# A change to a kernel

A Trainium2 kernel in Tile. Each change is traced through the code before it is run; then its result is given, and at the end why.

## The inputs

From the reference program:

~~~python
D_MODEL = 1024
BATCH = 1
SEQ = 512
DEPTH = 2
N_META = 16
BLOCK = 128
WINDOW = 128
ATT_HEADS = 8
ATT_KV_HEADS = 2
HEAD_DIM = 64
SSM_HEADS = 16
SSM_HEAD_DIM = 64
SSM_INNER = SSM_HEADS * SSM_HEAD_DIM
SSM_GROUPS = 2
SSM_STATE = 64
SSM_CONV = 4
CONF_DIM = D_MODEL
CONF_KERNEL = 31
D_FF = 4 * D_MODEL
EPS = 1e-6
LN_EPS = 1e-5
Q_W = ATT_HEADS * HEAD_DIM
KV_W = ATT_KV_HEADS * HEAD_DIM
BC_W = SSM_GROUPS * SSM_STATE
XBC_W = SSM_INNER + 2 * BC_W
S_Q = Q_W
S_K = S_Q + KV_W
S_V = S_K + KV_W
S_Z = S_V + SSM_INNER
S_XBC = S_Z + XBC_W
IN_W = S_XBC + SSM_HEADS
MIX_W = Q_W + SSM_INNER
N_EVEN = (DEPTH + 1) // 2
N_ODD = DEPTH // 2
FRONT_PAD = BLOCK - N_META
kernel_name = "hybrid_swa_ssd_conformer_trunk"
~~~

The reference program's inputs, by name, type and shape:

~~~text
x: float32 [1, 512, 1024]
meta_tokens: float32 [16, 1024]
mix_norm_even: float32 [1, 1024]
w_in: float32 [1, 1024, 3088]
ssm_conv_w: float32 [1, 4, 1280]
ssm_conv_b: float32 [1, 1280]
dt_bias: float32 [1, 16]
a_log: float32 [1, 16]
d_skip: float32 [1, 16]
ssm_norm_w: float32 [1, 1024]
q_norm: float32 [1, 64]
k_norm: float32 [1, 64]
sinks: float32 [1, 8]
w_out: float32 [1, 1536, 1024]
mix_norm_odd: float32 [1, 1024]
pw1_w: float32 [1, 1024, 2048]
pw1_b: float32 [1, 2048]
dw_w: float32 [1, 31, 1024]
dw_b: float32 [1, 1024]
ln_g: float32 [1, 1024]
ln_b: float32 [1, 1024]
pw2_w: float32 [1, 1024, 1024]
pw2_b: float32 [1, 1024]
mlp_norm: float32 [2, 1024]
w_up: float32 [2, 1024, 4096]
w_down: float32 [2, 4096, 1024]
~~~

## The kernel

This version passes the check below. Parts that the changes do not touch are left out, as marked.

~~~python
from collections import deque
from contextlib import ExitStack
import numpy as np
import concourse.bass as bass
import concourse.tile as tile
from concourse import mybir
from concourse._compat import with_exitstack
F32 = mybir.dt.float32
F32R = mybir.dt.float32r
BF16 = mybir.dt.bfloat16
AF = mybir.ActivationFunctionType
ALU = mybir.AluOpType
AX = mybir.AxisListType
D = 1024
KT = 8
NM = 16
SEQ = 512
T = SEQ + NM
DFF = 4096
HD = 64
TAPS = 31
NEG = -1e30
STREAM = ((0, 272), (272, 256))
BLOCKS = ((0, 1, 2), (3, 4))
def blk(c):
    return (0, NM) if c == 0 else (NM + 128 * (c - 1), 128)
_V = {}
# ... lines 28 to 33 left out
NV = _n
W_B, W_C, W_K, W_VV, W_Q, W_X, W_Z = 0, 1, 2, 3, 4, 8, 16
TABLE = {AF.Sqrt: 1, AF.Exp: 2, AF.Silu: 3, AF.Ln: 4, AF.Sigmoid: 5}
SEM = 70.0
URGENT = 0.5
LATE = 600.0
class Op:
    __slots__ = ("ways", "out", "inp", "lat", "late", "table", "dep")
    def __init__(self, ways, out, inp, lat=0.0, late=0.0, table=0):
        self.ways, self.out, self.inp, self.lat, self.late, self.table, self.dep = ways, out, inp, lat, late, table, 0.0
class Sched:
# ... lines 45 to 74 left out
    def depend(self, op):
        d = 0.0
        pe = op.ways[0][0] == "P"
        for ap in op.inp:
            d = max(d, self.part(ap)[0][0].max() + SEM)
        for ap in op.out:
            v, last = self.part(ap)
            d = max(d, last[0], v[1].max() + SEM)
            if not (pe or (op.ways[0][0] == "V" and ap.space == bass.MemoryType.PSUM)):
                d = max(d, v[0].max() + SEM)
        op.dep = d
    def start(self, op, way):
        e, ns, _, port = way[:4]
        t = max(op.dep, self.free[e])
        if port and e in "VG":
            t = max(t, self.port["G" if e == "V" else "V"])
        if e == "A" and op.table and op.table != self.table:
            ns += 1283
        return t, t + ns
# ... lines 94 to 116 left out
    def take(self, pool, shape, dtype, tag, bufs, name):
        slots = self.slots.setdefault((id(pool), tag), [])
        if len(slots) < bufs:
            slots.append([None, 0.0, f"{tag}_{len(slots)}", 0])
            slot = slots[-1]
        else:
            free = [x for x in slots if x[0] is None]
            if not free:
                return None
            slot = min(free, key=lambda x: x[1])
        t = pool.tile(list(shape), dtype, tag=slot[2], bufs=1, name=name)
        slot[0], slot[3] = t.tensor.name, 0
        n = 1
        for x in shape[1:]:
            n *= x
        self.mem[slot[0]] = (np.zeros((2, 4, n)), [slot[1]])
        self.home[slot[0]] = slot
        return t
    def drop(self, *tiles):
        for t in tiles:
            name = t.tensor.name
            slot = self.home.pop(name)
            slot[:2] = None, float(self.mem.pop(name)[0].max()) + SEM
    def spawn(self, gen, prio, name):
        self.threads.append([gen, prio, None, None, 0, name])
# ... lines 142 to 194 left out
    def run(self, until):
        while not until():
            self.step()
@with_exitstack
def trunk(ctx: ExitStack, tc: tile.TileContext, h0, vecs, cmat, atab, atab0, w_in, w_dt, w_out,
          w_up, w_dn, w_p1, w_p2, out):
    nc = tc.nc
    S = Sched()
    spawn, drop = S.spawn, S.drop
    uid = [0]
    def nm(p):
        uid[0] += 1
        return f"{p}{uid[0]}"
    def cols(ap):
        n = 1
        for x in ap.shape[1:]:
            n *= x
        return n
    sb = lambda ap: ap.space != bass.MemoryType.PSUM
    aps = lambda *xs: [x for x in xs if isinstance(x, bass.AP)]
    def TT(o, a, b, op, pool=False):
        n = cols(o)
        ways = [("V", 1.04 * n + 145, lambda: nc.vector.tensor_tensor(o, a, b, op=op), sb(a) and sb(b))]
        if pool:
            ways.append(("G", 2.17 * n + 170, lambda: nc.gpsimd.tensor_tensor(o, a, b, op=op), True))
        return Op(ways, [o], [a, b])
    def STT(o, a, s, b, op0, op1):
        return Op([("V", 1.04 * cols(o) + (145 if isinstance(s, float) else 206),
                    lambda: nc.vector.scalar_tensor_tensor(o, a, s, b, op0=op0, op1=op1), sb(a) and sb(b))],
                  [o], aps(a, s, b))
    def TS(o, a, s1, s2, op0, op1=None):
        kw = {} if op1 is None else {"op1": op1}
        fast = sb(o) and sb(a)
        return Op([("V", 0.52 * cols(o) + 210 if fast else 1.04 * cols(o) + 165,
                    lambda: nc.vector.tensor_scalar(o, a, s1, s2, op0=op0, **kw), fast)], [o], aps(a, s1, s2))
    def VEC(ns, fn, o, *inp, port=False):
        return Op([("V", ns, fn, port)], o if isinstance(o, list) else [o], list(inp))
    def ACT(o, a, f, scale=None, bias=None, accum=None):
        kw = {k: v for k, v in (("scale", scale), ("bias", bias), ("accum_out", accum)) if v is not None}
        ns = 0.836 * cols(o) + 192 + (95 if aps(scale, bias) else 0) + (200 if accum is not None else 0)
        return Op([("A", ns, lambda: nc.scalar.activation(o, a, f, **kw), False)], aps(o, accum), aps(a, scale, bias),
                  table=TABLE.get(f, 0))
    def CP(o, a):
        return Op([("A", 0.836 * cols(o) + 192, lambda: nc.scalar.copy(o, a), False)], [o], [a])
    def VCP(o, a):
        return Op([("V", 1.04 * cols(o) + 150, lambda: nc.vector.tensor_copy(o, a), sb(o) and sb(a))], [o], [a])
    def GCP(o, a):
        return Op([("G", 1.1 * cols(o) + 170, lambda: nc.gpsimd.tensor_copy(o, a), True)], [o], [a])
    def DMA(o, a, kb):
        return Op([("S", kb * 5.2, lambda: nc.sync.dma_start(o, a), False)], aps(o) if sb(o) and o.tensor.name in S.mem else [],
                  [a] if a.tensor.name in S.mem else [])
    def load(o, a, kb):
        S.part(o)
        return DMA(o, a, kb)
    def MM(ms, late=0.0):
        ns = 0.0
        for o, l, r, *_ in ms:
            n = cols(r)
            if r.dtype == F32R:
                ns += max(60.0, 0.4397 * n + 5.6)
            else:
                ns += max(214.0, 1.76 * n + 12) * (0.55 if l.shape[0] <= 64 or cols(l) <= 64 else 1.0)
        def go():
            for o, l, r, st, sp in ms:
                nc.tensor.matmul(o, lhsT=l, rhs=r, start=st, stop=sp)
        return Op([("P", ns, go, False)], [m[0] for m in ms], [x for m in ms for x in m[1:3]], lat=190.0, late=late)
    def TR(ts, late=LATE):
        def go():
            for o, a, i in ts:
                nc.tensor.transpose(o, a, i)
        return Op([("P", 100.0 * len(ts), go, False)], [t[0] for t in ts], [t[1] for t in ts], lat=190.0, late=late)
    def BM(*ms):
        return MM(ms, LATE)
    def take(pool, shape, dtype, tag, bufs, name=None):
        name = nm(name or tag)
        return lambda: S.take(pool, shape, dtype, tag, bufs, name)
    const = ctx.enter_context(tc.tile_pool(name="const", bufs=1))
    keep = ctx.enter_context(tc.tile_pool(name="keep", bufs=1))
    tmp = ctx.enter_context(tc.tile_pool(name="tmp", bufs=1))
    ps = ctx.enter_context(tc.tile_pool(name="ps", bufs=1, space=bass.MemoryType.PSUM))
    BANKS = {"mm": 3, "bg": 3, "at": 2}
    def bank(tag, name):
        return take(ps, [128, 512], F32, tag, BANKS[tag], name)
    wide = [0]
    def pmm(name):
        def f():
            t = bank("mm", name)()
            if t is None and sum(x[3] for x in S.slots.get((id(ps), "bg"), ()) if x[0]) < wide[0]:
                t = bank("bg", name)()
                if t is not None:
                    S.home[t.tensor.name][3] = 1
            return t
        return f
    wm = ctx.enter_context(tc.tile_pool(name="wm", bufs=1, side="right"))
    mx = ExitStack()
    mp = mx.enter_context(tc.tile_pool(name="mp", bufs=1, side="right"))
    mtx = ExitStack()
    mt = mtx.enter_context(tc.tile_pool(name="mt", bufs=1, side="right"))
    m1x = ExitStack()
    m1 = m1x.enter_context(tc.tile_pool(name="m1", bufs=1))
    SIZE = {"wm": 4, "wp": 8}
    POOLS = {"wm": (wm, 4, 4, 4)}
    vec = const.tile([128, NV], F32, name="vec")
    cm = const.tile([128, 394], F32, name="cm")
    ident, mle, ones = cm[:, 0:128], cm[:, 128:256], cm[:, 256:384]
    heads, pair = cm[:, 384:392], cm[:, 392:394]
    def V(name, i=0, n=1):
        return vec[:, _V[name] + i:_V[name] + i + n]
# ... lines 303 to 308 left out
    bias = [600.0]
    turn = deque(["wm"])
    def expect(srcs, tot, lead=0, cut=0):
        def pieces(src, k, end):
            while k < end:
                pool = turn[0]
                turn.rotate(-1)
                m = min(SIZE[pool], tot - k)
                plan.append((pool, src[:, k:k + m], m, None))
                uses.append(1)
                k += m
            return k
# ... lines 321 to 325 left out
    def expect_seven(pairs):
        for one, two in pairs:
            i = len(plan)
            half = lambda j, x: (j, 4 * x)
            plan.extend((("wp", one, 8, None), ("wp", two, 8, "raw"),
                         ("wm", (ALU.add, half(i + 1, 0), half(i + 1, 1)), 4, "sum"),
                         ("wm", (ALU.subtract, half(i, 0), half(i + 1, 0)), 4, "sum"),
                         ("wm", (ALU.subtract, half(i + 2, 0), half(i, 0)), 4, "sum"),
                         ("wm", (ALU.subtract, half(i, 1), half(i + 4, 0)), 4, "sum"),
                         ("wm", half(i + 1, 1), 4, "half")))
            uses.extend((4, 4, 2, 1, 2, 1, 1))
    uses = []
    def used_raw(*js):
        for j in js:
            uses[j] -= 1
            if not uses[j]:
                drop(raws.pop(j))
# ... lines 343 to 374 left out
    def source(i):
        j, x = plan[i][1] if plan[i][3] == "half" else (i, 0)
        return j, (lambda: raws[j][:, x:x + plan[i][2]])
# ... lines 378 to 414 left out
    def piece():
        i = at_piece[0]
        if plan[i][3] == "raw":
            i += 1
        at_piece[0] = i + 1
        yield lambda: i in ready
        hi, lo = ready.pop(i)
        return hi, lo, plan[i][2]
    def done_with(hi, lo):
        drop(hi, lo)
        used[0] += 1
    def products(p, pc, k0, ks, tot, x, w0=0, when=None, first=0):
        hi, lo, _ = pc
        xh, xl, c0, w = x
        for k in ks:
            if when is not None:
                yield lambda: when(k)
            yield MM([(p[:, :w], hi[:, k - k0], xh[:, k - w0, c0:c0 + w], k == first, False),
                      (p[:, :w], hi[:, k - k0], xl[:, k - w0, c0:c0 + w], False, False)])
        for k in ks:
            yield MM([(p[:, :w], lo[:, k - k0], xh[:, k - w0, c0:c0 + w], False, k == tot - 1)])
    def dense(name, nts, tot, xs, evac, lead=0, cut=0, when=None):
        nts = list(nts)
        held = []
# ... lines 439 to 477 left out
    def small(shape, tag, bufs=1):
        return tmp.tile(shape, F32, tag=tag, bufs=bufs, name=nm(tag))
    def rsqrt(r, t, v, then=None):
        yield ACT(t, v, AF.Sqrt)
        if then is not None:
            yield ACT(small([128, 1], "then"), ident[:, 0:1], then)
        yield VEC(6.2 * cols(r) + 150, lambda: nc.vector.reciprocal(r, t), r, t)
        yield TT(t, r, r, ALU.mult)
        yield TT(t, t, v, ALU.mult)
        yield TS(t, t, -0.5, 1.5, ALU.mult, ALU.add)
        yield TT(r, r, t, ALU.mult)
    rb = [keep.tile([128, 272], F32, name=f"rb{s}") for s in range(2)]
    acc = [keep.tile([128, 272], F32, name=f"acc{s}") for s in range(2)]
    def row_norm(s, a, blocks, eps, key, stay=False, then=None):
        nb = len(blocks)
        b0 = blk(blocks[0])[0]
# ... lines 494 to 510 left out
    def rank(c, r):
        return r if c < 3 else 2
    def par(gens, prio, name):
        left = [0]
        def run(g):
            yield from g
            left[0] -= 1
        for g in gens:
            left[0] += 1
            spawn(run(g), prio, name)
        yield lambda: left[0] == 0
    def after(*names):
        return lambda: all(n in done for n in names)
    def sumsq(a, x, first, begun, pool=False, at=None):
        n = x.shape[-1]
        if first:
            yield ACT(a[:, :n], x, AF.Square)
            begun.append(1)
        else:
            q = at if at is not None else (yield take(tmp, [128, 272], F32, "sqh", 2))
            yield ACT(q[:, :n], x, AF.Square)
            yield lambda: begun
            yield TT(a[:, :n], a[:, :n], q[:, :n], ALU.add, pool)
            if at is None:
                drop(q)
    def K(tag, dtype, name):
        return take(keep, [128, 8, 272], dtype, tag, 1, name)
# ... lines 538 to 540 left out
    xh = [mp.tile([128, 8, 272], F32R, name=f"xh{s}") for s in range(2)]
    xl = [mp.tile([128, 8, 272], F32R, name=f"xl{s}") for s in range(2)]
# ... lines 543 to 545 left out
        def one_(k):
            g = V("g_mix", k)
            hk = hin[s][:, k, :n]
            yield after(f"hin{s}{k}")
            yield ACT(xh[s][:, k, :n], hk, AF.Copy, scale=g)
            yield STT(xl[s][:, k, :n], hk, g, xh[s][:, k, :n].bitcast(F32), ALU.mult, ALU.subtract)
            entered[s].add(k)
        yield from par([one_(k) for k in range(8)], 2 * s, "enter")
# ... lines 554 to 556 left out
    rtok = mp.tile([128, 5], F32, name="rtok")
    def th_norm(s):
        n = STREAM[s][1]
        begun = []
        def one_(k):
            yield after(f"hin{s}{k}")
            yield from sumsq(acc[s], hin[s][:, k, :n], k == 0, begun)
        yield from par([one_(k) for k in range(8)], 1 + 2 * s, "norm")
        done.add(f"sq{s}")
        r = yield from row_norm(s, acc[s], BLOCKS[s], 1e-6, f"in{s}")
        done.add(f"rb{s}")
        yield VCP(rtok[:, BLOCKS[s][0]:BLOCKS[s][-1] + 1], r)
        done.add(f"rtok{s}")
    expa = const.tile([128, 16], F32, name="expa")
    dthl = m1.tile([128, 8, 32], F32R, name="dthl")
    mk = lambda name, w=16, dt=F32: mp.tile([128, 5, w], dt, name=name)
    dt, adt, ea, ew, dec = mk("dt"), mk("adt"), mk("ea"), mk("ew"), mk("dec", 8)
    adth, adtl = mk("adth", 16, F32R), mk("adtl", 16, F32R)
    mgtr = mp.tile([128, 128], F32R, name="mgtr")
    def scr(name):
        return take(m1, [128, T + 3], F32, "scr", 3, name)
    def scq(name, i, dtype=F32):
        return take(m1, [128, T], dtype, f"scq{i}", 1, name)
    def th_dt():
# ... lines 581 to 596 left out
        sml = lambda t, w=16: m1.tile([128, 5, w], F32, name=t)
# ... lines 598 to 610 left out
        yield ACT(e, e, AF.Exp, scale=-1.0)
# ... lines 612 to 633 left out
    bc = mp.tile([128, 2, T], F32, name="bc")
    kf = mp.tile([128, T], F32, name="kf")
    qf = mp.tile([128, 4, T], F32, name="qf")
    oh = mp.tile([128, 4, T], F32R, name="oh")
    ol = mp.tile([128, 4, T], F32R, name="ol")
    vtok = mp.tile([128, 5, 128], F32, name="vtok")
    def ev_in(n, ps_):
        yield after("rb0", "rb1")
        def scaled(d):
            for s in range(2):
                c0, w = STREAM[s]
                yield TT(d[:, c0:c0 + w], ps_[s][:, :w], rb[s][:, :w], ALU.mult)
                drop(ps_[s])
# ... lines 647 to 680 left out
    ORDER = [0, 1, *range(W_X, W_X + 4), 2, 3, 4, 5, *range(W_X + 4, W_X + 8), 6, 7, *range(16, 24)]
# ... lines 682 to 696 left out
    vspread = mt.tile([128, 4, 128], F32, name="vspread")
# ... lines 698 to 716 left out
    qns = mp.tile([128, 1], F32, name="qns")
    nsink = mp.tile([128, 8], F32, name="nsink")
    at = mp.tile([128, 8, 288], BF16, name="at")
    at0 = mp.tile([16, 8, 16], F32, name="at0")
# ... lines 721 to 739 left out
            def spread_back(i):
                q = yield bank("at", "qk_b")
                for c in BLOCKS[s]:
                    t0, w = blk(c)
                    yield BM(*((q[64 * j:64 * j + 64, t0 - c0:t0 - c0 + w], r[0:w, c, 2 * i + j:2 * i + j + 1].to_broadcast([w, 64]),
                                ident[0:w, 0:w], True, True) for j in range(2)))
                d = (kf if i == 0 else qf[:, i - 1])[:, c0:c0 + n]
                yield STT(d, d, V("kn") if i == 0 else qns, q[:, :n], ALU.mult, ALU.mult)
                drop(q)
# ... lines 749 to 752 left out
    def o_out(p, g, c):
        t0, w = blk(c)
        q0 = 64 * g
        pv = p[q0:q0 + 64, 0:4 * w].rearrange("p (i q) -> p i q", i=4)
        yield CP(oh[q0:q0 + 64, :, t0:t0 + w], pv)
        yield TT(ol[q0:q0 + 64, :, t0:t0 + w], pv, oh[q0:q0 + 64, :, t0:t0 + w].bitcast(F32), ALU.subtract)
    def att0():
# ... lines 760 to 766 left out
        m = mt.tile([16, 8], F32, name="a0m")
        e = mt.tile([16, 8], F32, name="a0e")
        d = mt.tile([16, 8], F32, name="a0d")
# ... lines 770 to 795 left out
    def att(c):
# ... lines 797 to 802 left out
        else:
            kc = mt.tile([128, 272], F32, tag="kc", bufs=1, name=nm("kc"))
# ... lines 805 to 813 left out
        m, e, d = ([mt.tile([128, 4], F32, tag=f"{tg}{g}", bufs=2, name=nm(tg)) for g in range(2)] for tg in ("am", "ae", "ad"))
        tab = lambda hh: at[:, hh, 144:288] if c == 1 else at[:, hh, 0:272]
        def ttr(p, g, i):
            return VEC(1.04 * nk + 230, lambda: nc.vector.tensor_tensor_reduce(
                Sx[g][:, i, :nk], p[:, :nk], tab(4 * g + i), 1.0, -1e30, op0=ALU.add, op1=ALU.max,
                accum_out=m[g][:, i:i + 1]), [Sx[g][:, i, :nk], m[g][:, i:i + 1]], p[:, :nk], tab(4 * g + i))
# ... lines 820 to 828 left out
        pm = mt.tile([128, 8, 16], F32, tag="pm", bufs=1, name=nm("pm"))
        def softmax(g):
# ... lines 831 to 837 left out
            yield VEC(150, lambda: nc.vector.reciprocal(d[g], d[g]), d[g], d[g])
            def scale(i):
                x = Sx[g][:, i, n0:n1]
                o = TS(x, x, d[g][:, i:i + 1], None, ALU.mult)
                o.ways += ACT(x, x, AF.Copy, scale=d[g][:, i:i + 1]).ways
                yield o
            def scale_m():
                yield TT(pm[:, 4 * g:4 * g + 4], Sx[g][:, :, m0:m0 + 16], d[g].unsqueeze(2).to_broadcast([128, 4, 16]), ALU.mult)
# ... lines 846 to 849 left out
        pmt = mt.tile([128, 128], F32, tag="pmt", bufs=1, name=nm("pmt"))
# ... lines 851 to 855 left out
            def turned(g):
                p = yield bank("at", "att_b")
                k0 = n0 + 128 * j
                yield TR([(p[:, i * 128:i * 128 + 128], Sx[g][:, i, k0:k0 + 128], ident) for i in range(4)])
                pts[g] = yield take(mt, [128, 512], F32, f"pt{g}", 1, "pt")
                yield CP(pts[g], p)
                drop(p)
# ... lines 863 to 874 left out
    def th_att():
        yield after("tables")
        spawn(att0(), 0.6, "att")
        for c in range(1, 5):
            if c == 3:
                yield after("qk1", "att2", "ssd2")
            spawn(att(c), rank(c, 0.6), "att")
            yield after(f"soft{c}")
    state = mp.tile([128, 512], F32, name="state")
    def ssd(c):
# ... lines 885 to 897 left out
        if c < 4:
            btok = yield take(mt, [128, 128], F32, "btok", 1, "btok")
            q = yield bank("bg", "ssd_b")
            yield TR([(q[:w, :128], bc[:, 0, t0:t0 + w], ident)])
            yield CP(btok[:w], q[:w, :128])
            drop(q)
        yield after("dt")
# ... lines 905 to 907 left out
        def inputs(g):
            yield after(f"x{g}")
            xdt[g] = yield take(mt, [128, 8, 64], F32, f"xdt{g}", 2, "xdt")
            q = yield bank("bg", "ssd_c")
            yield TR([(q[:w, k * 128:k * 128 + 128], xc[s][:, 4 * g + k, y0:y0 + w], ident) for k in range(4)])
            yield TT(xdt[g][:w], q[:w].rearrange("p (h d) -> p h d", h=8), bcast(dt, g), ALU.mult)
            drop(q)
            if c < 4:
                xw[g] = yield take(mt, [128, 8, 64], F32, f"xw{g}", 1, "xw")
                yield TT(xw[g][:w], xdt[g][:w], bcast(ew, g), ALU.mult, True)
# ... lines 918 to 943 left out
        def outcome(g):
            wt = [None, None]
            def decays(q4):
                h4 = 8 * g + 4 * q4
                wt[q4] = yield take(mt, [128, 4, 128], F32, "wt", 2, "wt")
                R = []
# ... lines 950 to 977 left out
            done.add(f"y{c}{g}")
        turned = [not c, not c]
        def turn(g):
            q = yield bank("bg", "ssd_h")
            yf = y[g].rearrange("p h d -> p (h d)")
            yield TR([(q[:, k * 128:k * 128 + w], yf[:w, k * 128:k * 128 + 128], ident[:w, :w]) for k in range(4)])
            drop(y[g])
            for k in range(4):
                x = xc[s][:, 4 * g + k, y0:y0 + w]
                yield STT(x, x, V("dskip", 4 * g + k), q[:, k * 128:k * 128 + w], ALU.mult, ALU.add)
            drop(q)
            turned[g] = True
        yield from par([turn(g) for g in range(2) if c] + [outcome(0), outcome(1)], rank(c, 0.5), "ssd")
        drop(cbm)
        done.add(f"ssd{c}")
    UR = lambda u: {0: 1.5, 2: 0.4}.get(u[0], 1)
    normed = [set(), set()]
    sh, sl = xh, xl
    def ssd_norm(s):
# ... lines 997 to 1000 left out
        def gated(c, g, a):
# ... lines 1002 to 1005 left out
            yield TT(x, x, z, ALU.mult, True)
            sq_ = yield take(mt, [128, 512], F32, f"pt{g}", 1, "sq")
            sq = sq_.rearrange("p (k t) -> p k t", k=4)[:, :, :w]
            yield ACT(sq, x, AF.Square)
            yield TT(sq[:, 0:2], sq[:, 0:2], sq[:, 2:4], ALU.add, True)
            yield TT(a[g][:, t0:t0 + w], sq[:, 0], sq[:, 1], ALU.add)
            drop(sq_)
            yield TT(x, x, V("ssmn", 4 * g, 4).unsqueeze(2).to_broadcast([128, 4, w]), ALU.mult, True)
        def unit(u, a):
# ... lines 1015 to 1021 left out
            v, r, t = (small([128, 4], f"rs_{x}sn{u[0]}")[:, :2 * nb] for x in "vrt")
            yield TS(v, p[:, :2 * nb], 1.0 / 512, 1e-6, ALU.mult, ALU.add)
            drop(p)
            yield from rsqrt(r, t, v)
# ... lines 1026 to 1029 left out
            def split_(g):
                x, xh_, xl_ = (part(u, g, t0, w) for u in (xc, sh, sl))
                yield TT(x, x, p[:, 256 * g:256 * g + w].unsqueeze(1).to_broadcast([128, 4, w]), ALU.mult)
                yield after("in")
                yield CP(xh_, x)
                yield TT(xl_, x, xh_.bitcast(F32), ALU.subtract, True)
                left[g] -= 1
                if not left[g]:
                    normed[s].update(range(4 * g, 4 * g + 4))
            yield from par([split_(g) for g in range(2)], UR(u), "ssd_norm")
# ... lines 1040 to 1043 left out
        yield from par([unit(u, a) for u in units], 1, "ssd_norm")
        drop(*a)
        done.add(f"norm{s}")
    def th_ssd():
        for c in range(5):
            if c == 3:
                yield after("norm0", "att2")
            spawn(ssd(c), rank(c, 0.5), "ssd")
            yield after(f"state{c}")
    def th_ssd_norm():
        for s in range(2):
            yield lambda: sz[s] is not None
            yield from ssd_norm(s)
    def tables():
        yield lambda: len(conv4) > 1
        for hh in range(8):
            raw = yield scr("atr")
            yield load(raw[:, :288], atab[:, hh], 144)
            yield CP(at[:, hh], raw[:, :288])
            drop(raw)
        yield load(at0, atab0, 8)
        done.add("tables")
    def load_h(s, k, n):
        c0, w = STREAM[s]
        yield load(hin[s][:, k:k + n, :w], h0[:, k:k + n, c0:c0 + w], 0.5 * n * w)
        for j in range(k, k + n):
            done.add(f"hin{s}{j}")
    def load_const():
        yield load(vec[:, 8:], vecs[:, 8:], 220)
        yield load(cm, cmat[:, 0:394], 197)
        raw = yield scr("mgt")
        yield load(raw[:, :128], cmat[:, 394:522], 64)
        yield VCP(mgtr, raw[:, :128])
        drop(raw)
        spawn(th_const(), 2, "const")
    def th_const():
        yield ACT(expa, V("alog", 0, 16), AF.Exp)
        yield TS(qns, V("qn"), HD ** -0.5, None, ALU.mult)
        yield TS(nsink, V("sink", 0, 8), -1.0, None, ALU.mult)
        done.add("const")
    def th_dtw():
        raw = yield scr("dtw")
        d = raw[:, :128].rearrange("p (k h) -> p k h", k=8)
        yield load(d, w_dt, 64)
        yield CP(dthl[:, :, 0:16], d)
        yield TT(dthl[:, :, 16:32], d, dthl[:, :, 0:16].bitcast(F32), ALU.subtract)
        drop(raw)
        done.add("dtw")
    def run_th(g, name):
        spawn(g, 2, name)
        yield lambda: True
    def pause(name):
        yield lambda: not any(th[5] == name for th in S.threads)
    def prep(cnt, s, xh_, xl_, g, key, blocks, eps=1e-6):
        def f(k, c0, n, p, other):
# ... lines 1099 to 1103 left out
            yield other(hp)
            yield ACT(x, hp, AF.Copy, scale=gk)
            yield STT(y, hp, gk, x.bitcast(F32), ALU.mult, ALU.subtract)
            cnt.add(k)
            yield CP(hk, hp)
            yield from sumsq(acc[s][:, xo:xo + n], hp, k == 0, begun, False, p[:, 256:512] if n == 256 else None)
            drop(p)
            cnt.add(("sq", k))
            if len(cnt) == 16:
                spawn(stats(), 0, "stats")
        begun = []
        def stats():
            c0 = blk(blocks[0])[0] - (STREAM[s][0] if key != "fn" else blk(blocks[0])[0])
            yield from row_norm(s, acc[s][:, c0:], blocks, eps, f"{key}{s}", False, AF.Sigmoid if key == "cn" else None)
            done.add(f"{key}{s}")
        return f
# ... lines 1120 to 1123 left out
    def next_inputs(s):
        drop(xc[s], sz[s])
        KHr[s] = yield K(f"kh{s}", F32R, f"nh{s}")
        KLr[s] = yield K(f"kl{s}", F32R, f"nl{s}")
    cnts = {}
    def has(key):
        return lambda k: k in cnts.setdefault(key, set())
    def out_proj(s, pr, early):
        c0, w = STREAM[s]
        X = ((oh, ol, c0, w), (sh[s], sl[s], 0, w))
        post = [None]
        def begin(n, p):
            hn = h[0][:, n, c0:c0 + w]
            hk = yield take(lt[0], [128, 272], F32, "ut", 2)
            yield load(hk[:, :w], h0[:, n, c0:c0 + w], 0.5 * w)
            yield CP(hn, p[:, :w])
            drop(p)
            yield TT(hn, hn, hk[:, :w], ALU.add, True)
            drop(hk)
            begun.add(n)
        def ev(n, p):
            if early:
                yield lambda: n in begun
                yield from add_and(post[0])(n, c0, w, p)
                return
            hk = yield take(lt[0], [128, 272], F32, "ut", 2)
            yield load(hk[:, :w], h0[:, n, c0:c0 + w], 0.5 * w)
            yield from post[0](n, c0, w, p, lambda u: TT(u, u, hk[:, :w], ALU.add))
            drop(hk)
        begun = set()
        for n in range(8 if early else 0):
            p = yield pmm(f"out{s}")
            pc = yield from piece()
            yield from products(p, pc, 0, range(4), 4, X[0])
            done_with(*pc[:2])
            spawn(begin(n, p), 3, f"out{s}ev")
        if not early:
            yield after(f"norm{s}")
        first = 4 if early else 0
        for n in range(8):
            p, k = (yield pmm(f"out{s}")), first
            while k < 12:
                pc = yield from piece()
                for a, b, x, w0, when in ((k, min(4, k + pc[2]), X[0], 0, None),
                                          (max(4, k), k + pc[2], X[1], 4, lambda k: k - 4 in normed[s])):
                    if a < b:
                        yield from products(p, pc, k, range(a, b), 12, x, w0, when, first)
                done_with(*pc[:2])
                k += pc[2]
            if n == 0:
                yield after(f"norm{s}")
                yield from next_inputs(s)
                post[0] = pr(s)
            spawn(ev(n, p), 0.5, f"out{s}ev")
    def mlp(layer, q, streams, lead=0, cut=4, dlead=0, dcut=6, late=None, last=None, inner=None):
        name = f"up{layer}{q}" + "".join("AB"[t[0]] for t in streams)
        late = q == 0 if late is None else late
        first, m = inner or (8 * q, 8)
        up = [set() for _ in streams]
        sums, raw = set(), {}
        def ev_up(n, i, p):
            s, _, _, xo, w, _, key, ah, al, _ = streams[i]
            j = n - first
            u = p[:, :w]
            if late:
                yield TS(u, u, 0.0, None, ALU.max)
            else:
                yield after(key)
                yield STT(u, u, 0.0, rb[s][:, :w], ALU.max, ALU.mult)
            if last:
                raw[s, j] = yield take(pool7[0], [128, 272], F32, "sq", 8)
                r = raw[s, j][:, :w]
                yield ACT(r, u, AF.Square)
                drop(p)
                sums.add((s, j))
                if s == 0 or j >= 4:
                    yield CP(ah[:, j, :w], r)
                    yield TT(al[:, j, :w], r, ah[:, j, :w].bitcast(F32), ALU.subtract)
                    up[i].add(j)
                return
            yield ACT(u, u, AF.Square)
            yield CP(ah[:, j, :w], u)
            yield TT(al[:, j, :w], u, ah[:, j, :w].bitcast(F32), ALU.subtract)
            drop(p)
            up[i].add(j)
        def ev_dn(n, i, p):
            s, _, _, _, w, c0, key, _, _, post = streams[i]
            if late:
                r2 = acc[s][:, :w]
                yield after(key)
                if (key, 1) not in done:
                    done.add((key, 1))
                    yield TT(r2, rb[s][:, :w], rb[s][:, :w], ALU.mult)
                    done.add((key, 2))
                yield after((key, 2))
                yield TT(p[:, :w], p[:, :w], r2, ALU.mult)
            yield from post(n, c0, w, p)
        nts = [first + j for j in (SEVEN if last else range(m))]
        if last:
            summed = [set() for _ in range(4)]
            flat.clear()
            for t, x in (("U", TAPS - 1 + T), ("Y", T)):
                flat.append((yield take(pool7[0], [128, 8 * x], F32R, t, 1)))
            for k in range(4):
                spawn(sums_of(k, streams[0][4], sums, raw, up, summed), 1, name + "sum")
        yield from dense(name, nts, 8, [t[1:5] for t in streams], ev_up, lead, cut, [has(t[6]) for t in streams])
        name = name.replace("up", "dn")
        if last:
            yield from seven(name, streams, up, summed, last)
        else:
            yield from dense(name, range(8), m, [(t[7], t[8], 0, t[4]) for t in streams], ev_dn,
                             dlead, dcut, [(lambda k, u=u: k in u) for u in up])
    SEVEN = (0, 4, 1, 5, 2, 6, 3, 7)
    flat = []
    pool7 = []
    def slot(t, j, k, w=256):
        if t in (2, 4):
            return flat[0][:, 1088 * k + 544 * (t // 4) + 272 * j:][:, :w]
        return flat[1][:, 1024 * k + 512 * (t // 3) + 256 * j:][:, :w]
    def sums_of(k, w, there, raw, up, summed):
# ... lines 1244 to 1257 left out
        for i, t in ((1, x1), (3, y1), (2, y2), (4, x2)):
            n = w if i in (2, 4) else 256
            hi, lo = slot(i, 0, k, n), slot(i, 1, k, n)
            yield CP(hi, t[:, :n])
            yield TT(lo, t[:, :n], hi.bitcast(F32), ALU.subtract, True)
            drop(t)
            summed[i - 1].add(k)
    def seven(name, streams, up, summed, part):
        w = streams[0][4]
        (ah, al), (bh, bl) = (t[7:9] for t in streams)
        ca, cb = (t[5] for t in streams)
        ops = {"X1": (lambda k: ah[:, k, :w], lambda k: al[:, k, :w], lambda k: k in up[0], w),
               "X2": (lambda k: ah[:, k + 4, :w], lambda k: al[:, k + 4, :w], lambda k: k + 4 in up[0], w),
# ... lines 1271 to 1275 left out
        def sbank():
            t = pmm(name)()
            return t if t is not None else bank("at", name)()
        def product(p, hi, lo, x, first, last_, ks=range(4)):
            xh_, xl_, when, n = ops[x]
            for k in ks:
                yield lambda: when(k)
                yield MM([(p[:, :n], hi[:, k], xh_(k), first and k == 0, False),
                          (p[:, :n], hi[:, k], xl_(k), False, False)])
            for k in ks:
                yield MM([(p[:, :n], lo[:, k], xh_(k), False, last_ and k == 3)])
        def ev(n, b, at):
            m1 = yield take(pool7[0], [128, 272], F32, "sq", 8)
            u = yield take(pool7[0], [128, 272], F32, "sq", 8)
            u7 = yield take(pool7[0], [128, 272], F32, "sq", 8)
            yield lambda: "M1" in at
            yield CP(m1[:, :w], b[0][:, :w])
            at.add("m1")
            yield lambda: "M6" in at
            yield TT(u[:, :w], m1[:, :w], b[3][:, :w], ALU.add)
            drop(b[3])
            yield TT(u7[:, :256], u[:, :256], b[2][:, 0:256], ALU.add)
            drop(b[2])
            if w > 256:
                yield VCP(u7[:, 256:w], u[:, 256:w])
            yield TT(u[:, :256], u[:, :256], b[1][:, 0:256], ALU.add)
            left = [2]
            def end(*ts):
                for t in ts:
                    drop(t)
            def last_of(t):
                left[0] -= 1
                if not left[0]:
                    drop(t)
            def p11():
                yield from part(n, ca, w, m1[:, :w], lambda: b[0][:, :w], ALU.add, lambda: "M2" in at)
                end(m1, b[0])
            def p22():
                yield from part(n + 1, cb, 256, u7[:, :256], lambda: b[1][:, 0:256], ALU.add, lambda: "M5" in at)
                at.add("22")
                last_of(u7)
            def p12():
                yield from part(n, cb, 256, u[:, :256], lambda: b[1][:, 256:512], ALU.add, lambda: "M3" in at)
                yield lambda: "22" in at
                end(u, b[1])
            def p21():
                yield from part(n + 1, ca, w, u7[:, :w], lambda: b[4][:, :w], ALU.subtract, lambda: "M4" in at)
                end(b[4])
                last_of(u7)
            for g in (p22(), p11(), p12(), p21()):
                spawn(g, 0.5, name + "ev")
        for n in range(0, 8, 2):
# ... lines 1328 to 1334 left out
            for ks in ((0, 1, 2), (3,)) if n == 0 else (range(4),):
                for i, (t, m, pc) in enumerate(terms):
                    if pc is None:
                        b.append((yield sbank))
                        pc = yield from piece()
# ... lines 1340 to 1359 left out
        drop(*flat)
    def add_h(n, c0, w, p):
        hn = h[0][:, n, c0:c0 + w]
        yield TT(hn, p[:, :w], hn, ALU.add)
        drop(p)
    def add_part(n, c0, w, x, y, op, when):
        hn = h[0][:, n, c0:c0 + w]
        yield TT(hn, hn, x, ALU.add, True)
        yield when
        yield TT(hn, hn, y(), op)
    def add_and(post):
        def f(n, c0, w, p):
            yield from post(n, c0, w, p, lambda u: TT(u, u, h[0][:, n, c0:c0 + w], ALU.add))
        return f
    def plan_mlp(layer, q, lead=0, cut=4, dlead=0, dcut=6, last=False, inner=None):
        first, m = inner or (8 * q, 8)
        expect([w_up[layer, first + j] for j in (SEVEN if last else range(m))], 8, lead, cut)
        if last:
            expect_seven([[w_dn[layer, n + i, :, first:first + 8] for i in range(2)] for n in range(0, 8, 2)])
        else:
            expect([w_dn[layer, n, :, first:first + m] for n in range(8)], m, dlead, dcut)
    def warm():
        z = at.rearrange("p h k -> p (h k)")[:, 0:512]
        yield VEC(300, lambda: nc.vector.memset(z, 0.0), z)
        p = yield bank("at", "warm")
        for _ in range(11):
            yield Op([("P", 430, lambda: nc.tensor.matmul(p, lhsT=z[:, 0:128], rhs=z, start=True, stop=True), False)], [p], [z])
        drop(p)
    def main():
# ... lines 1389 to 1405 left out
        X = [(xh[s], xl[s], 0, STREAM[s][1]) for s in range(2)]
        lead = []
        for n in range(2):
            p = yield bank("mm", "in")
            pcs = []
            for k in (0, 4):
                pcs.append((yield from piece()))
                yield from products(p, pcs[-1], k, range(k, k + 4), 8, X[0], 0, lambda k: k in entered[0])
            lead.append((p, pcs))
        for n in range(2):
            p, pcs = lead[n]
            q = yield bank("at", "in")
            for k, pc in zip((0, 4), pcs):
# ... lines 1419 to 1438 left out
        hp = ctx.enter_context(tc.tile_pool(name="hp", bufs=1))
        h[0] = hp.tile([128, 8, T], F32, name="h")
        lt[0] = ctx.enter_context(tc.tile_pool(name="lt", bufs=1))
# ... lines 1442 to 1444 left out
        A = [(0, KHr[0], KLr[0], 0, STREAM[0][1], STREAM[0][0], "nx0"), None]
        a0 = (xh[0], xl[0])
        yield from mlp(0, 0, [(*A[0], *a0, add_h)], 2, 4, 2, 4)
        yield from mlp(0, 1, [(*A[0], *a0, add_h)], 0, 0, 2, 4)
        yield after("norm1", "att4")
        for x in ("ssd", "att", "ssd_norm"):
            yield from pause(x)
        mtx.close()
        wp = ctx.enter_context(tc.tile_pool(name="wp", bufs=1))
# ... lines 1454 to 1456 left out
        expect([w_out[n] for n in range(8)], 12)
        plan_mlp(0, 2, 0, 0, 2, 3, inner=(16, 4))
        plan_mlp(0, 3, last=True)
        plan_mlp(0, 2, 0, 0, 2, 3, inner=(20, 4))
        expect([w_p1[n] for n in range(16)], 8, 4, 6)
        for q in range(3):
# ... lines 1463 to 1468 left out
        for q in range(3):
            plan_mlp(1, q, 2 if q == 0 else 0, 6, 2)
        plan_mlp(1, 3, last=True)
        over.append(True)
        wide[0] = 1
        yield from out_proj(1, pr, False)
        A[1] = (1, KHr[1], KLr[1], 0, STREAM[1][1], STREAM[1][0], "nx1")
        yield from pause("dn01Aev")
        yield from pause("out1ev")
        mx.close()
        lp = ctx.enter_context(tc.tile_pool(name="lp", bufs=1))
        AH = [[lp.tile([128, 8, 272], F32R, name=f"a{'hl'[j]}{s}") for j in range(2)] for s in range(2)]
        cc = [cnts.setdefault(f"cn{s}", set()) for s in range(2)]
        prc = [add_and(prep(cc[s], s, KHr[s], KLr[s], "g_odd", "cn", BLOCKS[s])) for s in range(2)]
        hasU = [set(), set()]
        def th_conv(s):
            c0 = NM if s == 0 else STREAM[s][0]
            n = 256
            for k4 in (0, 4):
                p = []
                for i in range(2):
                    p.append((yield bank("at", "conv")))
                for j in range(TAPS):
                    for i in range(4):
                        k = k4 + i
                        yield lambda: k in hasU[s]
                        u = U[:, k, c0 + j:c0 + j + n]
                        o = p[i // 2][:, n * (i % 2):n * (i % 2) + n]
                        if j == 0:
                            yield TS(o, u, V("dww", k * TAPS), V("dwb", k), ALU.mult, ALU.add)
                        else:
                            yield STT(Y[:, k, c0:c0 + n] if j == TAPS - 1 else o, u, V("dww", k * TAPS + j), o,
                                      ALU.mult, ALU.add)
                drop(*p)
                done.add(f"conv{s}{k4}")
        def pw1(s, lead):
            c0, n = STREAM[s]
            sgs = {}
            def ev(i, _, p):
                yield after(f"cn{s}")
                t = p[:, :n]
                yield TT(t, t, rb[s][:, :n], ALU.mult)
                k = i // 2
                if i % 2 == 0:
                    sg = yield take(lp, [128, 272], F32, "sg", 2)
                    yield ACT(sg[:, :n], t, AF.Sigmoid, bias=V("pb1", 8 + k))
                    drop(p)
                    sgs[k] = sg
                else:
                    yield lambda: k in sgs
                    yield STT(U[:, k, TAPS - 1 + c0:TAPS - 1 + c0 + n], t, V("pb1", k), sgs[k][:, :n],
                              ALU.add, ALU.mult)
                    drop(p, sgs[k])
                    hasU[s].add(k)
            yield from dense(f"pw1{s}", range(16), 8, [(KHr[s], KLr[s], 0, n)], ev, lead, 6, [has(f"cn{s}")])
        def th_ln(s, dh, dl, guard):
            c0 = NM if s == 0 else STREAM[s][0]
            n = 256
            blocks = (1, 2) if s == 0 else (3, 4)
            yk = lambda k: Y[:, k, c0:c0 + n]
            p = yield bank("bg", "ln")
            for k in range(8):
                yield after(f"conv{s}{k // 4 * 4}")
                yield BM((p[:, :n], ones, yk(k), k == 0, k == 7))
            halves = []
            def places(p, *at):
                halves[:] = [p[:, i:i + n] for i in at]
            def place():
                return lambda: [halves.pop()] if halves else None
            q = yield bank("bg", "lnq")
            places(q, 0, n)
            halves.append(p[:, n:2 * n])
            a = yield take(lp, [128, 256], F32, "lna", 1)
            begun = []
            def centred(k):
                yield STT(yk(k), p[:, :n], -1.0 / D, yk(k), ALU.mult, ALU.add)
                if k:
                    u, = yield place()
                    yield from sumsq(a, yk(k), False, begun, False, u)
                    halves.append(u)
                else:
                    yield from sumsq(a, yk(k), True, begun)
            yield from par([centred(k) for k in range(8)], 1, "ln_")
            drop(p, q)
            r = yield from row_norm(s, a, blocks, 1e-5, f"ln{s}", True)
            drop(a)
            yield guard
            q = yield bank("bg", "lnq")
            places(q, 0, n)
            halves.append(r[:, n:2 * n])
            def split_(k):
                u, = yield place()
                yield STT(yk(k), yk(k), V("lng", k), r[:, :n], ALU.mult, ALU.mult)
                yield ACT(u, yk(k), AF.Silu, bias=V("lnb", k))
                yield CP(dh[:, k, :n], u)
                yield TT(dl[:, k, :n], u, dh[:, k, :n].bitcast(F32), ALU.subtract)
                halves.append(u)
                cnts.setdefault(f"ln{s}", set()).add(k)
            yield from par([split_(k) for k in range(8)], 1, "ln_")
            drop(r, q)
        def pw2(s, dh, dl, post):
            c0 = NM if s == 0 else STREAM[s][0]
            def ev(n, _, p):
                yield from post(n, c0, 256, p, lambda u: STT(u, u, V("pb2", n), h[0][:, n, c0:c0 + 256], ALU.add, ALU.add))
            yield from dense(f"pw2{s}", range(8), 8, [(dh, dl, 0, 256)], ev, 0, 0, [has(f"ln{s}")])
            done.add(f"pw2{s}")
        yield from mlp(0, 2, [(*A[0], *AH[0], add_h)], 0, 0, 2, 3, inner=(16, 4))
        wide[0] = 2
        bias[0] = 600.0
        pool7.append(lp)
        yield from mlp(0, 3, [(*A[0], *AH[0], None), (*A[1], *AH[1], None)], last=add_part)
        wide[0] = 1
        yield from mlp(0, 2, [(*A[0], *AH[0], prc[0])], 0, 0, 2, 3, inner=(20, 4))
        U = yield take(lp, [128, 8, TAPS - 1 + T], F32, "U", 1)
        Y = yield take(lp, [128, 8, T], F32, "Y", 1)
        yield Op([("G", 400, lambda: nc.gpsimd.memset(U[:, :, 0:TAPS - 1], 0.0), True)], [U[:, :, 0:TAPS - 1]], [])
        spawn(th_conv(0), 3, "conv")
        bias[0] = 3000.0
        yield from pw1(0, 4)
        spawn(th_ln(0, KHr[0], KLr[0], lambda: len(hasU[0]) == 8), 1, "ln")
        for q in range(3):
            yield from mlp(0, q, [(*A[1], *AH[1], add_h if q < 2 else prc[1])], 0, 0, 2, late=False)
        spawn(th_conv(1), 3, "conv")
        yield from pw1(1, 4)
        yield from pause("ln")
        fc = [cnts.setdefault(f"fn{s}", set()) for s in range(2)]
        prf = [prep(fc[s], s, KHr[1 - s], KLr[1 - s], "g_mlp1", "fn", (1, 2) if s == 0 else (3, 4)) for s in range(2)]
        spawn(th_ln(1, *AH[1], lambda: True), 1, "ln")
        yield from pw2(0, KHr[0], KLr[0], prf[0])
        F = [(s, KHr[1 - s], KLr[1 - s], 0, 256, (NM, STREAM[1][0])[s], f"fn{s}") for s in range(2)]
        def fin_part(n, c0, w, x, y, op, when):
            hn = h[0][:, n, c0:c0 + w]
            yield TT(hn, hn, x, ALU.add, True)
            yield when
            o = yield take(lt[0], [128, 272], F32, "ut", 2)
            yield TT(o[:, :w], hn, y(), op)
            yield DMA(out[n * 128:n * 128 + 128, c0 - NM:c0 - NM + w], o[:, :w], 128)
            drop(o)
        for q in range(3):
            yield from mlp(1, q, [(*F[0], *AH[0], add_h)], 2 if q == 0 else 0, 6, 2)
        yield from pause("ln")
        drop(U, Y)
        bias[0] = 0.0
        yield from pw2(1, *AH[1], prf[1])
        for q in range(3):
            yield from mlp(1, q, [(*F[1], *AH[1], add_h)], 2 if q == 0 else 0, 6, 2)
        wide[0] = 2
        bias[0] = 600.0
        yield from mlp(1, 3, [(*F[0], *AH[0], None), (*F[1], *AH[1], None)], last=fin_part)
    with tc.manual_schedule():
        nc.sync.dma_start(vec[:, 0:8], vecs[:, 0:8])
        S.part(vec)[0][0][:, :8] = 2500.0
        for g, p, n in ((main(), 5, "main"), (th_load(), 0, "load"), (th_cast(), 1, "cast"), (th_sum(), 1, "sum"),
                        (th_low(), lambda: 1 if split[0] - used[0] < 3 else 4, "low")):
            spawn(g, p, n)
        while S.threads:
            S.step()
def _tiles(w):
    K, N = w.shape
    return w.reshape(K // 128, 128, N // 128, 128).transpose(2, 1, 0, 3)
def _consts():
    import numpy as np
    i = np.arange(128)
    cm = np.zeros((128, 522), np.float32)
# ... lines 1633 to 1650 left out
def kernel(**inputs):
# ... lines 1652 to 1661 left out
    parts = {
# ... lines 1663 to 1666 left out
        "qn": np.tile(a["q_norm"][0], 2)[:, None], "kn": np.tile(a["k_norm"][0], 2)[:, None],
        "pb1": col(a["pw1_b"][0]),
        "dww": a["dw_w"][0].reshape(TAPS, 8, 128).transpose(2, 1, 0).reshape(128, 8 * TAPS),
        "dwb": col(a["dw_b"][0]), "lng": col(a["ln_g"][0]), "lnb": col(a["ln_b"][0]), "pb2": col(a["pw2_b"][0]),
        "dtb": rep(a["dt_bias"][0]), "alog": rep(a["a_log"][0]), "sink": rep(a["sinks"][0]),
    }
# ... lines 1673 to 1684 left out
    w_p2 = _tiles(a["pw2_w"][0])
    nc = _bacc.Bacc("TRN2", target_bir_lowering=False, num_devices=1)
    arrays, args = {}, []
    for name, v in (("h0", h0), ("vecs", vecs), ("cmat", cm), ("atab", tab), ("atab0", tab0), ("w_in", w_in),
# ... lines 1689 to 1691 left out
        args.append(nc.dram_tensor(f"in_{name}", v.shape, mybir.dt.from_np(v.dtype), kind="ExternalInput").ap())
    o = nc.dram_tensor("out_t", (D, SEQ), F32, kind="ExternalOutput").ap()
# ... lines 1694 to 1698 left out
~~~

## The check

Each version is built for the chip and then run in the instruction-level simulator with its race detector on. The run must end, and the outputs must be finite and agree with the reference within bounds. A version can fail by a data race, a semaphore race, a deadlock, NaN or inf, wrong values, a read of memory that it has not written, or a refusal by the build. The simulator fills memory that was never written with NaN and refuses most reads of bytes that still belong to an earlier tile. Tile gives a tile its slot at its first write; tiles of one tag take their slots in the order in which the code first writes them, while other ready work may be reordered; a deadlock over slots is found when the kernel is built. The race detector takes semaphore waits and drains, with what follows from them, as order. Queue order serves between TensorE's matmuls and transposes, except in the row-tile case below; on another engine it does not order a compute instruction's write after an earlier compute instruction's read, whatever the distance. It also counts as data races, when nothing orders them, two engines on one PSUM bank and 32-partition quadrant, reads included; two matmuls from different row tiles of one tiling mode into one bank and quadrant; and two Pool instructions in which different Q7 cores both read or both write the same 16 partitions, the cores being counted from each operand's start partition. A wait on an engine's compute instruction covers its earlier compute instructions. Most reads of SBUF or PSUM bytes last written under another tensor's name are refused, padding included.

## Change 1, to the kernel above

~~~diff
--- before.py
+++ after.py
@@ -1175,7 +1175,7 @@
                 yield from next_inputs(s)
                 post[0] = pr(s)
             spawn(ev(n, p), 0.5, f"out{s}ev")
-    def mlp(layer, q, streams, lead=0, cut=4, dlead=0, dcut=6, late=None, last=None, inner=None):
+    def mlp(layer, q, streams, lead=0, cut=4, dlead=0, dcut=6, late=None, last=None, inner=None, tot=None):
         name = f"up{layer}{q}" + "".join("AB"[t[0]] for t in streams)
         late = q == 0 if late is None else late
         first, m = inner or (8 * q, 8)
@@ -1186,7 +1186,7 @@
             j = n - first
             u = p[:, :w]
             if late:
-                yield TS(u, u, 0.0, None, ALU.max)
+                yield ACT(u, u, AF.Relu)
             else:
                 yield after(key)
                 yield STT(u, u, 0.0, rb[s][:, :w], ALU.max, ALU.mult)
@@ -1209,6 +1209,14 @@
         def ev_dn(n, i, p):
             s, _, _, _, w, c0, key, _, _, post = streams[i]
             if late:
+                if tot is not None and late != "last":
+                    if late == "first":
+                        tot[n] = yield take(pool7[0], [128, 272], F32, "sq", 8)
+                        yield CP(tot[n][:, :w], p[:, :w])
+                    else:
+                        yield TT(tot[n][:, :w], tot[n][:, :w], p[:, :w], ALU.add)
+                    drop(p)
+                    return
                 r2 = acc[s][:, :w]
                 yield after(key)
                 if (key, 1) not in done:
@@ -1216,6 +1224,9 @@
                     yield TT(r2, rb[s][:, :w], rb[s][:, :w], ALU.mult)
                     done.add((key, 2))
                 yield after((key, 2))
+                if tot is not None:
+                    yield TT(p[:, :w], tot[n][:, :w], p[:, :w], ALU.add)
+                    drop(tot.pop(n))
                 yield TT(p[:, :w], p[:, :w], r2, ALU.mult)
             yield from post(n, c0, w, p)
         nts = [first + j for j in (SEVEN if last else range(m))]
@@ -1495,7 +1506,7 @@
                         u = U[:, k, c0 + j:c0 + j + n]
                         o = p[i // 2][:, n * (i % 2):n * (i % 2) + n]
                         if j == 0:
-                            yield TS(o, u, V("dww", k * TAPS), V("dwb", k), ALU.mult, ALU.add)
+                            yield ACT(o, u, AF.Identity, scale=V("dww", k * TAPS), bias=V("dwb", k))
                         else:
                             yield STT(Y[:, k, c0:c0 + n] if j == TAPS - 1 else o, u, V("dww", k * TAPS + j), o,
                                       ALU.mult, ALU.add)
@@ -1586,8 +1597,10 @@
         bias[0] = 3000.0
         yield from pw1(0, 4)
         spawn(th_ln(0, KHr[0], KLr[0], lambda: len(hasU[0]) == 8), 1, "ln")
+        tot = {}
+        when = ("first", "next", "last")
         for q in range(3):
-            yield from mlp(0, q, [(*A[1], *AH[1], add_h if q < 2 else prc[1])], 0, 0, 2, late=False)
+            yield from mlp(0, q, [(*A[1], *AH[1], prc[1])], 0, 0, 2, late=when[q], tot=tot)
         spawn(th_conv(1), 3, "conv")
         yield from pw1(1, 4)
         yield from pause("ln")
@@ -1605,7 +1618,7 @@
             yield DMA(out[n * 128:n * 128 + 128, c0 - NM:c0 - NM + w], o[:, :w], 128)
             drop(o)
         for q in range(3):
-            yield from mlp(1, q, [(*F[0], *AH[0], add_h)], 2 if q == 0 else 0, 6, 2)
+            yield from mlp(1, q, [(*F[0], *AH[0], add_h)], 2 if q == 0 else 0, 6, 2, late=when[q], tot=tot)
         yield from pause("ln")
         drop(U, Y)
         bias[0] = 0.0
~~~

### Trace

1. The diff, hunk by hunk.
   - `mlp` gains `tot=None`.
   - `ev_up`, late branch: the in-place clamp of PSUM `u` moves from `TS ... ALU.max` to `ACT(u, u, AF.Relu)`.
   - `ev_dn`: with `tot` and a `late` other than "last", the product goes to `tot[n]`, a `[128, 272]` F32 tile of tag "sq" (8 slots, pool `lp`), or is added to it. `p` is dropped and the generator returns.
   - `ev_dn`, "last": `tot[n]` is added into `p` before the multiply by `r2 = acc[s][:, :w]`.
   - `th_conv`: tap 0 becomes an ACT Identity with pointer scale and bias, written to a PSUM half bank.
   - Layer 0, stream 1, quarters 0..2: `late=when[q]`, `tot=tot`, post `prc[1]`.
   - Layer 1, stream 0, quarters 0..2: `late=when[q]`, `tot=tot`, post `add_h`.

2. Is Relu legal and equal here? `u` is fp32 PSUM. The PSUM page allows 4-byte PSUM writes by ScalarE and the ScalarE page lists relu in every table set, so `TABLE.get` giving 0 is right. The value is max(u, 0), as before. The next `ACT(u, u, AF.Square)` reads it on the same engine under a Tile dependency. Nothing fails here.

3. Does the new conv tap compute the same thing? It gives `dww*u + dwb`, the old expression, and both pointers are `[128, 1]` fp32 slices of `vec`. For `i` = 0, 1 the halves 0:256 and 256:512 of one bank are written by ACT, while the first taps on V may touch the other half. The skill's PSUM page makes such a pair a collision if it is unordered; Tile orders any same-bank pair of two engines within a tensor. Tap j = 1 reads `o` after the ACT write by that tracking. The scheduler's `depend` also counts both operands. This hunk holds.

4. Are there enough "sq" slots? Earlier "sq" users are `raw` (the tiles that `sums_of` works on), `m1`, `u` and `u7`, inside `mlp(0, 3, last=...)`. Part of `sums_of` is left out, so its drops are only partly visible; the printed ones release their tiles. `seven` ends in `drop(*flat)`, with its later lines omitted. In quarter 0, n = 0..7 takes eight slots. In quarter 1 nothing is taken. In quarter 2 `drop(tot.pop(n))` returns them one by one. `th_conv`, `pw1` and `th_ln` use "sg", "lna" and banks, but not "sq". Layer 1 starts with an empty dict, takes eight again and frees them before `mlp(1, 3, last=...)` needs them. The slots already exist, so no SBUF growth is visible.

5. Does `tot[n]` exist when read? "first" sets it through the take, then `CP` writes `:w`, w = 256. "next" reaches n only after eight up tiles of the following quarter and their down products. Reads cover `:w` only, so no unwritten column is read. `TT(p, tot, p, add)` has one PSUM and one SBUF input, within the single-PSUM-input rule.

6. Is the algebra right? Old: sum of W·(relu(u)·rb)². New: (sum of W·relu(u)²)·rb². These are equal because rb depends on the token column only. It requires `r2` to hold rb² for every n = 0..7 of the last quarter.

7. Who writes `acc[1]` in that interval? In layer 0, "last", key "nx1":
   - n = 0: `("nx1", 1)` is not in `done`, since the other stream 1 call was the `last=` one. So `TT(r2, rb[1], rb[1], mult)` puts rb² in `acc[1][:, :256]`, and then `p` is multiplied by it.
   - Next comes `yield from post(n, c0, w, p)` with post `prc[1] = add_and(prep(cc[1], 1, ...))`.
   - `prep`'s `f` ends in `sumsq(acc[s][:, xo:xo + n], hp, k == 0, begun, ...)`, s = 1. The line that sets `xo` is left out. With k = 0 `sumsq` issues `ACT(a[:, :n], x, AF.Square)`.
   
   So `acc[1]` now holds hp₀² instead of rb². With n = 256 and a 272-column tile, any `xo` from 0 to 16 overlaps nearly all of `r2`.

8. Is `r2` rebuilt for n = 1? `if (key, 1) not in done` is false from then on, and `after((key, 2))` is already satisfied. The code then runs `TT(p[:, :w], p[:, :w], r2, ALU.mult)` on `acc[1]` as it stands. Could all eight multiplies issue before the first Square? One n needs 8 k-tiles × 3 matmuls × about 118 ns = 2.8 µs of TensorE time. n = 0's chain of about seven operations, each near 0.4 µs, ends after roughly 3.5 µs. So n = 1 may or may not escape, but n = 2 (about 3.5 µs, since with `dlead` = 2 the first two n end close together) and a middle one, n = 4 (about 9 µs), likely come after the Square. At n = 7 `acc[1]` holds several summed squares. Banks do not allow postponing either: each `p` must pass through its own `ev_dn` to be dropped.

9. Might this be a race instead? `acc[1]` is one named tile, and Tile orders each write and read in issue order. The accesses are therefore ordered, and the contents are wrong. No wait is missing and no byte is unwritten.

10. Did the earlier version avoid the meeting? It had `late=False` for these quarters, and `late` calls elsewhere carried `add_h`, which leaves `acc` alone. The clash is new.

11. The same question for layer 1, stream 0: "last" uses `add_h`, and `acc[0]` is last used by the "fn0" statistics, which `after(key)` follows. `prf[1]` works on `acc[1]`. That half is sound.

12. How large is the error? For most n, the contribution of three quarters of layer 0's MLP on stream 1 is multiplied by elementwise squares of the residual instead of a per-token 1/mean-square. The sum of squares for "cn1" is also fed by those wrong values, and any late multiply or add order mixes them further. Because each wrong hp re-enters `acc[1]`, the values may grow from n to n. Whether they overflow to inf depends on weight scales in lines not printed and on how many tiles lag. A finite but wrong result is certain at least for the middle tiles.

13. Weighing. Relu, Identity, slots, the order of `tot` and operand legality all close. The certain fault is that `acc[1]` serves as both `r2` and the running sum of squares in layer 0's last quarter. The forecast is finite wrong values for tokens of stream 1, with overflow as the lesser possibility.

Verdict before the run: it gives wrong values (chance of passing: 4 in 100).

### Result

The version produced NaN or inf.

~~~text
NonfiniteError: dt.float32@dn02B1720_10071_set:[[512, 128], [1, 256]]_acted has 21221 nonfinite elements, 64.7613525390625%
~~~

## Trying a fix

Steps 7 and 8 found this fault: `acc[1]` is both `r2` and the sum of squares. The tile `dn02B1720` is a stream 1 down product of quarter 2; 21221 of its 32768 elements, 64.76 percent, overflowed. The repair reads `rb[s]` twice and keeps `acc` out of it.

~~~diff
--- before.py
+++ after.py
@@ -1218,14 +1218,16 @@
                     drop(p)
                     return
-                r2 = acc[s][:, :w]
+                r2 = (acc if tot is None else rb)[s][:, :w]
                 yield after(key)
-                if (key, 1) not in done:
+                if tot is None and (key, 1) not in done:
                     done.add((key, 1))
                     yield TT(r2, rb[s][:, :w], rb[s][:, :w], ALU.mult)
                     done.add((key, 2))
-                yield after((key, 2))
-                if tot is not None:
+                if tot is None:
+                    yield after((key, 2))
+                else:
                     yield TT(p[:, :w], tot[n][:, :w], p[:, :w], ALU.add)
                     drop(tot.pop(n))
+                    yield TT(p[:, :w], p[:, :w], r2, ALU.mult)
                 yield TT(p[:, :w], p[:, :w], r2, ALU.mult)
             yield from post(n, c0, w, p)
~~~

With `tot`, both multiplies read `rb[s]`. The statistics of "cn1" that likely rewrite `rb[1]` start only when all eight tiles have been squared, hence after every multiply, and layer 1 keeps `rb[0]` intact for its last quarter. No tile is added. One more vector operation per product shifts the schedule, so a new slot trouble at the build, or a bank trouble hidden behind the overflow, remains possible, but looks unlikely. Chance of passing: 86 in 100.

The patched version passed the check.

The run confirms that with `r2` off `acc[1]` the check passes; it was not run on a chip. This cures the fault: `rb[s]` stays unsquared, so later readers of it are safe. It gives up the shared square, at one more vector multiply per down product of the last quarter. The lines of `row_norm` that use `rb[s]` and the line that sets `xo` are left out, so the statement about when `rb[1]` is rewritten, and the exact overlap in `acc[1]`, rest partly on lines not printed. The cause says "overflowed", but the message counts only "nonfinite elements" and does not separate inf from NaN. No run tested the Relu or convolution hunk alone.

## Why change 1 failed

A factor kept in a scratch tile holds only until the next writer of that tile, and Tile orders the accesses without keeping the value. That rule is the code's own dataflow. Before the change, `late=False` scaled the clamped up products by `rb[s]` in `ev_up` and built no `r2`, so `prc[1]` had `acc[1]` to itself. The same arithmetic would harm a chip (not run).

The trace in hindsight. Steps 7 and 8 reached the cause. The forecast failed at step 12, which called a finite result certain "at least for the middle tiles" and left overflow to unprinted weight scales.

It noted that each wrong hp re-enters `acc[1]` but never iterated it. With v the unscaled product and h the residual, `TT(p[:, :w], p[:, :w], r2, ALU.mult)` followed by Square and add gives acc′ ≈ acc + (v·acc + h)². Once v²·acc is well above one, the exponent of the value about doubles per tile, and over up to seven rounds that can leave fp32. The printed lines showed this loop, though not the exact tile at which it overflows.

Step 12's claim of certainty therefore had no support, and step 13 repeated it by ranking overflow as the lesser possibility. Steps 10 and 11 hold by the printed calls. The patched version kept both layers' `late=when[q]` but took the factor off `acc` in layer 1 too, so its pass does not test step 11.

To carry over. When a change moves a scratch factor's use next to a post-step that writes the same tile, check who else writes that tile between uses. If the overwritten factor feeds its own next value through a square, iterate the recurrence over all trips before choosing between wrong values and overflow.
